# Start-up of the first QKV weight chunk: the high-part conversion shared between the Scalar and Vector engines, and the order of high and low weight products in `first_chunk`

A Trainium2 kernel in raw Bass, reviewed for correctness before it was run.

## The reference

~~~python
import jax, jax.numpy as jnp
from jax import lax
import numpy as np
D_MODEL = 1024
BATCH = 1
SEQ = 256
DEPTH = 2
N_MIXERS = 2
NORM_EPS = 1e-6
GDN_K_HEADS = 8
GDN_V_HEADS = 16
GDN_HEAD_K = 128
GDN_HEAD_V = 128
GDN_CONV = 4
GDN_CHUNK = 64
GDN_QK = GDN_K_HEADS * GDN_HEAD_K
GDN_V = GDN_V_HEADS * GDN_HEAD_V
GDN_CONV_DIM = 2 * GDN_QK + GDN_V
GDN_PROJ = GDN_CONV_DIM + GDN_V + 2 * GDN_V_HEADS
SC_WIDTH = 2 * D_MODEL
SC_CONV = 3
SC_PROJ = 4 * SC_WIDTH
N_GDN_LAYERS = (DEPTH + 1) // 2
N_SC_LAYERS = DEPTH // 2
def rms_norm(x, w):
    xf = x.astype(jnp.float32)
    y = xf * lax.rsqrt(jnp.mean(xf * xf, axis=-1, keepdims=True) + NORM_EPS)
    return y * w.astype(jnp.float32)
def l2_normalize(x):
    xf = x.astype(jnp.float32)
    return xf * lax.rsqrt(jnp.sum(xf * xf, axis=-1, keepdims=True) + NORM_EPS)
def causal_depthwise_conv(x, w):
    width = w.shape[0]
    t = x.shape[1]
    xp = jnp.pad(x, ((0, 0), (width - 1, 0), (0, 0)))
    return sum(w[j] * xp[:, j:j + t] for j in range(width))
def chunked_gated_delta_rule(q, k, v, g, beta):
    b, h, t, dk = q.shape
    dv = v.shape[-1]
    c = GDN_CHUNK
    n = t // c
    q = q * (dk ** -0.5)
    kb = k * beta[..., None]
    vb = v * beta[..., None]
    q, k, kb = [a.reshape(b, h, n, c, dk) for a in (q, k, kb)]
    vb = vb.reshape(b, h, n, c, dv)
    g = jnp.cumsum(g.reshape(b, h, n, c), axis=-1)
    incl = jnp.tril(jnp.ones((c, c), dtype=bool))
    strict = jnp.tril(jnp.ones((c, c), dtype=bool), k=-1)
    diff = g[..., :, None] - g[..., None, :]
    decay = jnp.where(incl, jnp.exp(jnp.where(incl, diff, 0.0)), 0.0)
    a_mat = jnp.where(strict, jnp.einsum('bhnid,bhnjd->bhnij', kb, k) * decay, 0.0)
    ia = a_mat + jnp.eye(c, dtype=a_mat.dtype)
    u = lax.linalg.triangular_solve(ia, vb, left_side=True, lower=True, unit_diagonal=True)
    w = lax.linalg.triangular_solve(ia, kb * jnp.exp(g)[..., None], left_side=True, lower=True,
                                    unit_diagonal=True)
    qk = jnp.where(incl, jnp.einsum('bhnid,bhnjd->bhnij', q, k) * decay, 0.0)
    q_dec = q * jnp.exp(g)[..., None]
    g_last = g[..., -1]
    k_dec = k * jnp.exp(g_last[..., None] - g)[..., None]
    state_decay = jnp.exp(g_last)
    def step(s, xs):
        q_c, k_c, u_c, w_c, qk_c, sd_c = xs
        v_new = u_c - jnp.einsum('bhck,bhkv->bhcv', w_c, s)
        o_c = jnp.einsum('bhck,bhkv->bhcv', q_c, s) + jnp.einsum('bhij,bhjv->bhiv', qk_c, v_new)
        s = s * sd_c[..., None, None] + jnp.einsum('bhck,bhcv->bhkv', k_c, v_new)
        return s, o_c
    xs = tuple(jnp.moveaxis(a, 2, 0) for a in (q_dec, k_dec, u, w, qk, state_decay))
    s0 = jnp.zeros((b, h, dk, dv), dtype=jnp.float32)
    _, o = lax.scan(step, s0, xs)
    return jnp.moveaxis(o, 0, 2).reshape(b, h, t, dv)
def gated_deltanet_mixer(h, w_in, conv_w, a_log, dt_bias, norm_w, w_out):
    bsz, t, _ = h.shape
    proj = h @ w_in
    qkv, z, b_logit, a_logit = jnp.split(
        proj, [GDN_CONV_DIM, GDN_CONV_DIM + GDN_V, GDN_CONV_DIM + GDN_V + GDN_V_HEADS], axis=-1)
    qkv = jax.nn.silu(causal_depthwise_conv(qkv, conv_w))
    q, k, v = jnp.split(qkv, [GDN_QK, 2 * GDN_QK], axis=-1)
    rep = GDN_V_HEADS // GDN_K_HEADS
    q = jnp.repeat(l2_normalize(q.reshape(bsz, t, GDN_K_HEADS, GDN_HEAD_K)), rep, axis=2)
    k = jnp.repeat(l2_normalize(k.reshape(bsz, t, GDN_K_HEADS, GDN_HEAD_K)), rep, axis=2)
    v = v.reshape(bsz, t, GDN_V_HEADS, GDN_HEAD_V).astype(jnp.float32)
    beta = jax.nn.sigmoid(b_logit.astype(jnp.float32))
    g = -jnp.exp(a_log.astype(jnp.float32)) * jax.nn.softplus(
        a_logit.astype(jnp.float32) + dt_bias.astype(jnp.float32))
    to_bht = lambda a: jnp.swapaxes(a, 1, 2)
    o = chunked_gated_delta_rule(to_bht(q), to_bht(k), to_bht(v), to_bht(g), to_bht(beta))
    o = jnp.swapaxes(o, 1, 2)
    gate = jax.nn.silu(z.reshape(bsz, t, GDN_V_HEADS, GDN_HEAD_V).astype(jnp.float32))
    o = rms_norm(o, norm_w) * gate
    return o.reshape(bsz, t, GDN_V).astype(h.dtype) @ w_out
def short_conv_mixer(h, w_in, conv_w, w_out):
    u, b_gate, c_gate, z = jnp.split(h @ w_in, 4, axis=-1)
    y = b_gate * causal_depthwise_conv(c_gate * u, conv_w)
    return (y * jax.nn.silu(z)) @ w_out
def first_inputs(seed: int = 0) -> dict:
    key = jax.random.key(seed)
    ks = jax.random.split(key, 12)
    f32 = jnp.float32
    x = jax.random.normal(ks[0], (BATCH, SEQ, D_MODEL), f32)
    pre_norm_w = 1.0 + 0.05 * jax.random.normal(ks[1], (DEPTH, D_MODEL), f32)
    post_norm_w = 1.0 + 0.05 * jax.random.normal(ks[2], (DEPTH, D_MODEL), f32)
    gdn_w_in = jax.random.normal(ks[3], (N_GDN_LAYERS, D_MODEL, GDN_PROJ), f32) * D_MODEL ** -0.5
    gdn_conv_w = jax.random.normal(ks[4], (N_GDN_LAYERS, GDN_CONV, GDN_CONV_DIM), f32) * GDN_CONV ** -0.5
    gdn_A_log = jnp.log(jax.random.uniform(ks[5], (N_GDN_LAYERS, GDN_V_HEADS), f32, 1.0, 16.0))
    dt = jnp.exp(jax.random.uniform(ks[6], (N_GDN_LAYERS, GDN_V_HEADS), f32,
                                    float(np.log(1e-3)), float(np.log(1e-1))))
    gdn_dt_bias = dt + jnp.log(-jnp.expm1(-dt))
    gdn_norm_w = 1.0 + 0.05 * jax.random.normal(ks[7], (N_GDN_LAYERS, GDN_HEAD_V), f32)
    gdn_w_out = jax.random.normal(ks[8], (N_GDN_LAYERS, GDN_V, D_MODEL), f32) * GDN_V ** -0.5
    sc_w_in = jax.random.normal(ks[9], (N_SC_LAYERS, D_MODEL, SC_PROJ), f32) * D_MODEL ** -0.5
    sc_conv_w = jax.random.normal(ks[10], (N_SC_LAYERS, SC_CONV, SC_WIDTH), f32) * SC_CONV ** -0.5
    sc_w_out = jax.random.normal(ks[11], (N_SC_LAYERS, SC_WIDTH, D_MODEL), f32) * SC_WIDTH ** -0.5
    return {"x": x, "pre_norm_w": pre_norm_w, "post_norm_w": post_norm_w,
            "gdn_w_in": gdn_w_in, "gdn_conv_w": gdn_conv_w, "gdn_A_log": gdn_A_log,
            "gdn_dt_bias": gdn_dt_bias, "gdn_norm_w": gdn_norm_w, "gdn_w_out": gdn_w_out,
            "sc_w_in": sc_w_in, "sc_conv_w": sc_conv_w, "sc_w_out": sc_w_out}
def first_block(x, pre_norm_w, post_norm_w, gdn_w_in, gdn_conv_w, gdn_A_log, gdn_dt_bias, gdn_norm_w,
              gdn_w_out, sc_w_in, sc_conv_w, sc_w_out):
    for i in range(DEPTH):
        h = rms_norm(x, pre_norm_w[i]).astype(x.dtype)
        j = i // N_MIXERS
        if i % N_MIXERS == 0:
            y = gated_deltanet_mixer(h, gdn_w_in[j], gdn_conv_w[j], gdn_A_log[j], gdn_dt_bias[j],
                                     gdn_norm_w[j], gdn_w_out[j])
        else:
            y = short_conv_mixer(h, sc_w_in[j], sc_conv_w[j], sc_w_out[j])
        x = x + rms_norm(y, post_norm_w[i]).astype(x.dtype)
    return x
DEPTH_2 = 1
RET_HEADS = D_MODEL // 256
RET_QK_DIM = D_MODEL
RET_V_DIM = 2 * D_MODEL
RET_HEAD_QK = RET_QK_DIM // RET_HEADS
RET_HEAD_V = RET_V_DIM // RET_HEADS
RET_CHUNK = 128
ROPE_BASE = 10000.0
GN_EPS = 1e-5
CONV_DIM = D_MODEL
CONV_WIDTH = 31
LN_EPS = 1e-5
RMS_EPS = 1e-6
IN_SPLITS = (RET_QK_DIM, RET_QK_DIM, RET_V_DIM, RET_V_DIM, CONV_DIM, CONV_DIM, CONV_DIM, D_MODEL, D_MODEL)
IN_WIDTH = sum(IN_SPLITS)
def rmsnorm(x, g):
    xf = x.astype(jnp.float32)
    y = xf * lax.rsqrt(jnp.mean(xf * xf, axis=-1, keepdims=True) + RMS_EPS)
    return (y * g.astype(jnp.float32)).astype(x.dtype)
def layernorm(x, g, b):
    xf = x.astype(jnp.float32)
    mu = jnp.mean(xf, axis=-1, keepdims=True)
    var = jnp.mean(jnp.square(xf - mu), axis=-1, keepdims=True)
    y = (xf - mu) * lax.rsqrt(var + LN_EPS)
    return (y * g.astype(jnp.float32) + b.astype(jnp.float32)).astype(x.dtype)
def head_groupnorm(o):
    of = o.astype(jnp.float32)
    mu = jnp.mean(of, axis=-1, keepdims=True)
    var = jnp.mean(jnp.square(of - mu), axis=-1, keepdims=True)
    return (of - mu) * lax.rsqrt(var + GN_EPS)
def rotary(t, positions):
    dh = t.shape[-1]
    half = dh // 2
    inv_freq = ROPE_BASE ** (-jnp.arange(half, dtype=jnp.float32) / half)
    ang = positions.astype(jnp.float32)[..., None] * inv_freq
    cos = jnp.cos(ang)[:, :, None, :]
    sin = jnp.sin(ang)[:, :, None, :]
    t1, t2 = t[..., :half], t[..., half:]
    return jnp.concatenate([t1 * cos - t2 * sin, t1 * sin + t2 * cos], axis=-1)
def retention_chunkwise(q, k, v):
    B, S, H, dk = q.shape
    dv = v.shape[-1]
    C = RET_CHUNK
    N = S // C
    log_g = jnp.log1p(-jnp.exp2(-5.0 - jnp.arange(H, dtype=jnp.float32)))
    idx = jnp.arange(C, dtype=jnp.float32)
    diff = idx[:, None] - idx[None, :]
    causal = diff >= 0
    decay_mask = jnp.where(causal, jnp.exp(log_g[:, None, None] * jnp.where(causal, diff, 0.0)), 0.0)
    xi = jnp.exp(log_g[:, None] * (idx + 1.0))
    zeta = jnp.exp(log_g[:, None] * (C - 1.0 - idx))
    g_chunk = jnp.exp(log_g * C)
    def to_chunks(t):
        return t.reshape(B, N, C, H, t.shape[-1]).transpose(1, 0, 3, 2, 4)
    def step(state, inp):
        qc, kc, vc = inp
        scores = jnp.einsum('bhid,bhjd->bhij', qc, kc) * decay_mask[None]
        inner = jnp.einsum('bhij,bhje->bhie', scores, vc)
        cross = jnp.einsum('bhid,bhde->bhie', qc, state) * xi[None, :, :, None]
        new_state = state * g_chunk[None, :, None, None] + jnp.einsum(
            'bhjd,bhje->bhde', kc * zeta[None, :, :, None], vc)
        return new_state, inner + cross
    state0 = jnp.zeros((B, H, dk, dv), jnp.float32)
    _, o = lax.scan(step, state0, (to_chunks(q), to_chunks(k), to_chunks(v)))
    return o.transpose(1, 0, 3, 2, 4).reshape(B, S, H, dv)
def causal_depthwise_conv_2(u, w, b):
    out = lax.conv_general_dilated(
        u, w[:, None, :].astype(u.dtype), window_strides=(1,),
        padding=[(CONV_WIDTH - 1, 0)],
        dimension_numbers=('NWC', 'WIO', 'NWC'),
        feature_group_count=u.shape[-1])
    return out + b.astype(u.dtype)
def second_inputs(seed: int = 0) -> dict:
    key = jax.random.key(seed)
    ks = jax.random.split(key, 16)
    f32 = jnp.float32
    x = jax.random.normal(ks[0], (BATCH, SEQ, D_MODEL), f32)
    c = jax.random.normal(ks[1], (BATCH, D_MODEL), f32)
    offsets = jax.random.randint(ks[2], (BATCH, 1), 0, 4096, dtype=jnp.int32)
    positions = offsets + jnp.arange(SEQ, dtype=jnp.int32)[None, :]
    w_ada = jax.random.normal(ks[3], (DEPTH_2, D_MODEL, 3 * D_MODEL), f32) * (0.1 * D_MODEL ** -0.5)
    b_ada = jax.random.normal(ks[4], (DEPTH_2, 3 * D_MODEL), f32) * 0.02
    pre_norm_g = 1.0 + 0.05 * jax.random.normal(ks[5], (DEPTH_2, D_MODEL), f32)
    w_in = jax.random.normal(ks[6], (DEPTH_2, D_MODEL, IN_WIDTH), f32) * D_MODEL ** -0.5
    conv_w = jax.random.normal(ks[7], (DEPTH_2, CONV_WIDTH, CONV_DIM), f32) * CONV_WIDTH ** -0.5
    conv_b = jax.random.normal(ks[8], (DEPTH_2, CONV_DIM), f32) * 0.02
    conv_ln_g = 1.0 + 0.05 * jax.random.normal(ks[9], (DEPTH_2, CONV_DIM), f32)
    conv_ln_b = jax.random.normal(ks[10], (DEPTH_2, CONV_DIM), f32) * 0.02
    w_ret_out = jax.random.normal(ks[11], (DEPTH_2, RET_V_DIM, D_MODEL), f32) * RET_V_DIM ** -0.5
    w_conv_out = jax.random.normal(ks[12], (DEPTH_2, CONV_DIM, D_MODEL), f32) * CONV_DIM ** -0.5
    w_out = jax.random.normal(ks[13], (DEPTH_2, D_MODEL, D_MODEL), f32) * D_MODEL ** -0.5
    post_norm_g = 1.0 + 0.05 * jax.random.normal(ks[14], (DEPTH_2, D_MODEL), f32)
    return {"x": x, "c": c, "positions": positions, "w_ada": w_ada, "b_ada": b_ada,
            "pre_norm_g": pre_norm_g, "w_in": w_in, "conv_w": conv_w, "conv_b": conv_b,
            "conv_ln_g": conv_ln_g, "conv_ln_b": conv_ln_b, "w_ret_out": w_ret_out,
            "w_conv_out": w_conv_out, "w_out": w_out, "post_norm_g": post_norm_g}
def second_block(x, c, positions, w_ada, b_ada, pre_norm_g, w_in, conv_w, conv_b,
              conv_ln_g, conv_ln_b, w_ret_out, w_conv_out, w_out, post_norm_g):
    B, S, _ = x.shape
    split_at = [int(v) for v in np.cumsum(IN_SPLITS)[:-1]]
    for l in range(DEPTH_2):
        mod = c @ w_ada[l] + b_ada[l]
        shift, scale, gate = jnp.split(mod, 3, axis=-1)
        h = rmsnorm(x, pre_norm_g[l]) * (1.0 + scale[:, None, :]) + shift[:, None, :]
        proj = h @ w_in[l]
        q, k, v, z_ret, u_val, u_gate, z_conv, g_a, g_b = jnp.split(proj, split_at, axis=-1)
        qh = rotary(q.reshape(B, S, RET_HEADS, RET_HEAD_QK).astype(jnp.float32), positions)
        kh = rotary(k.reshape(B, S, RET_HEADS, RET_HEAD_QK).astype(jnp.float32), positions) * RET_HEAD_QK ** -0.5
        vh = v.reshape(B, S, RET_HEADS, RET_HEAD_V).astype(jnp.float32)
        ret = head_groupnorm(retention_chunkwise(qh, kh, vh)).reshape(B, S, RET_V_DIM).astype(x.dtype)
        y_a = (ret * jax.nn.silu(z_ret)) @ w_ret_out[l]
        a = u_val * jax.nn.sigmoid(u_gate)
        a = causal_depthwise_conv_2(a, conv_w[l], conv_b[l])
        a = jax.nn.silu(layernorm(a, conv_ln_g[l], conv_ln_b[l]))
        y_b = (a * jax.nn.silu(z_conv)) @ w_conv_out[l]
        merged = jax.nn.sigmoid(g_a) * y_a + jax.nn.sigmoid(g_b) * y_b
        y = merged @ w_out[l]
        x = x + gate[:, None, :] * rmsnorm(y, post_norm_g[l])
    return x
def setup_inputs(seed=0):
    out = dict(first_inputs(seed))
    for name, value in second_inputs(seed + 1).items():
        if name != "x":
            out[name + "_2"] = value
    return out
def reference(
    x, pre_norm_w, post_norm_w, gdn_w_in, gdn_conv_w, gdn_A_log, gdn_dt_bias, gdn_norm_w,
    gdn_w_out, sc_w_in, sc_conv_w, sc_w_out, c_2, positions_2, w_ada_2, b_ada_2, pre_norm_g_2,
    w_in_2, conv_w_2, conv_b_2, conv_ln_g_2, conv_ln_b_2, w_ret_out_2, w_conv_out_2, w_out_2,
    post_norm_g_2,
):
    x = first_block(
        x, pre_norm_w, post_norm_w, gdn_w_in, gdn_conv_w, gdn_A_log, gdn_dt_bias, gdn_norm_w,
        gdn_w_out, sc_w_in, sc_conv_w, sc_w_out,
    )
    return second_block(
        x, c_2, positions_2, w_ada_2, b_ada_2, pre_norm_g_2, w_in_2, conv_w_2, conv_b_2,
        conv_ln_g_2, conv_ln_b_2, w_ret_out_2, w_conv_out_2, w_out_2, post_norm_g_2,
    )
_drawn_inputs = setup_inputs
def setup_inputs(seed=0):
    import zlib
    import numpy as np
    out = dict(_drawn_inputs(seed))
    spreads = {}
    factors = {'b_ada_2': 4.65,
     'pre_norm_g_2': 8.0,
     'conv_b_2': 23.637,
     'conv_ln_g_2': 8.0,
     'conv_ln_b_2': 42.948,
     'post_norm_g_2': 8.0}
    for name, (base, spread) in spreads.items():
        noise = np.random.default_rng([zlib.crc32(name.encode()), seed]).standard_normal(out[name].shape)
        drawn = base * np.exp(spread * noise) if base else spread * noise
        out[name] = __import__('jax').numpy.asarray(drawn.astype(out[name].dtype))
    for name, factor in factors.items():
        out[name] = (out[name] * factor).astype(out[name].dtype)
    return out
~~~

## The kernel before

This version passed the check below.

Parts that the change does not touch are left out, as marked.

~~~python
import math
from contextlib import ExitStack
import numpy as np
import concourse.bass as bass
from concourse import mybir
F32 = mybir.dt.float32
F32R = mybir.dt.float32r
I32 = mybir.dt.int32
ACT = mybir.ActivationFunctionType
ALU = mybir.AluOpType
AX_X = mybir.AxisListType.X
P = 128
SEQ = 256
NT = SEQ // P
D = 1024
KT = D // P
KH2 = KT // 2
ROPE_BASE = 10000.0
RMS_EPS = 1e-6
NORM_EPS = 1e-5
VH, KH = 16, 8
HD = 128
GQK, GV = KH * HD, VH * HD
GCONV = 4
GQKV = 2 * GQK + GV
SCW = 2 * D
SCONV = 3
RH, RDK, RDV = 4, 256, 512
CW = 31
CPAD = CW - 1
HG = 4
NPAIR = VH // HG
NLEV = 7
BS = 32
SQ_ROWS = 24
NB = P // BS
QKV = [4, 5, 6, 7, 0, 1, 2, 3] + list(range(8, 16))
GROUPS = [(0, 0), (1, 0), (0, 1), (1, 1), (2, 0), (3, 0), (2, 1), (3, 1)]
STAGE1 = [4, 6, 8, 10]
ROUNDS = STAGE1[-1] + 8
OUT_FROM = ROUNDS - 6
Z_AHEAD = 7
OUT_SPLITS = [(0, 0, 1), (2, 1, 0), (OUT_FROM, 1, 1), (OUT_FROM + 3, 2, 0), (OUT_FROM + 4, 2, 1), (OUT_FROM + 5, 3, 0)]
CC = 256
RING = 4
PHASES = [("qkv", 16), ("z", 8), ("gdn_out", 8), ("sc_in", 32), ("sc_out", 8), ("glu", 8), ("qk", 8), ("v", 8),
          ("zret", 8), ("zconv", 4), ("gates", 8), ("ret_out", 8), ("conv_out", 4), ("w_out", 4)]
ORDER = [name for name, _ in PHASES]
READ_BY = {name: "act" if name in ("z", "v", "zret", "zconv", "gates") else "dve" for name in ORDER}
DEEP = ("gdn_out", "sc_out", "ret_out")
CW2 = 2 * CC
OUT_PIECES = 2
HANDED = [name for before, name in zip(ORDER, ORDER[1:]) if READ_BY[name] != READ_BY[before]]
FIRST = {}
COUNT = dict(PHASES)
# ... lines 56 to 59 left out
CHUNKS = _g
ADA = 3
assert COUNT["sc_in"] == 4 * KT
MOD_PARTS = ADA * (KT + 1) + 2 * ADA + 1
C_ID, C_ONE, C_LOW, C_FLOOR, C_M0, C_M0T, C_MASK = 0, 1, 2, 3, 4, 5, 6
NCONST = C_MASK + NLEV - 1
KEYS = {6: (0, 1), 7: (2,), 9: (3,), 10: (4,), 11: (5, 6), 12: (7,)}
BLOCKS_AT = (12, 14, 16, 17)
KEY_BANK = (5, 7, 4, 5, 7, 4, 5, 6)
FALLS = {7: (3,), 10: (6, 7)}
FALLS_V = {7: (0, 1, 2), 8: (4, 5)}
FALLS_ORDER = (0, 1, 2, 4, 5)
EXPS = {8: (0, 1, 2, 3), 11: (4, 5, 6, 7)}
MASKS = {8: (0, 1), 9: (2,), 10: (3,), 12: (4, 5), 13: (6, 7)}
KEPT = {11: (4,), 12: (5, 6), 13: (7,)}
LATE = 4
V_PRE, V_PRE2, V_BADA, V_CB, V_LG, V_LB, V_C, V_SC = 0, 16, 24, 48, 56, 64, 72, 80
ANGLE_STEPS = 12
E_LEAST = 0.5 * math.log(RMS_EPS) - 0.1
EYE, T_SIDE, S_BASE = 3, 4, 5
G_ROW = 32
def build(nc, x_in, pre_norm_w, post_norm_w, gdn_w_in, gdn_conv_w, gdn_A_log, gdn_dt_bias, gdn_norm_w, gdn_w_out,
# ... lines 82 to 84 left out
    with ctx:
        def sem(name):
            return ctx.enter_context(nc.semaphore(name))
        base = (nc.sbuf_base + 63) // 64 * 64
        fence = ctx.enter_context(nc.sbuf_tensor("fence", [P, (nc.sbuf_usable_end - base) // 64 * 16 - 16], F32))
# ... lines 90 to 102 left out
        K = 1024
# ... lines 104 to 142 left out
        G = at("G", o_ar + 32 * K, [P, VH, SEQ])
        kept = zo[:, :, 3 * CW2:4 * CW2].rearrange("p t (u e n) -> p t u e n", u=2, e=2)
        PT = at("PT", o_ar + 48 * K, [P, NT, VH, P])
# ... lines 146 to 151 left out
        LT = at("LT", o_yT, [P, NT, VH, P])
# ... lines 153 to 157 left out
        S = [qkvT[:, 0:VH, 0:P], S1[:, :, :]]
# ... lines 159 to 200 left out
        psum = ctx.enter_context(nc.psum_tensor("psum", [P, 8, 512], F32))
        def bank(b, inner=SEQ):
            return psum[:, b, :].rearrange("p (a n) -> p a n", n=inner)
        raw_ready = [sem(f"raw_ready{s}") for s in range(RING)]
        hi_ready, lo_ready = sem("hi_ready"), sem("lo_ready")
        half_done = sem("half_done")
        bank_free = sem("bank_free")
# ... lines 208 to 217 left out
            sem(n) for n in ("turned", "hx_ready", "hhi_ready", "h_ready"))
        y_ready, post_rstd = sem("y_ready"), sem("post_rstd")
        x_ready = sem("x_ready")
        out_done = sem("out_done")
        y_squared, first_done = sem("y_squared"), sem("first_done")
        post_std, pre_std, o_std, gn_std = (
            sem(n) for n in ("post_std", "pre_std", "o_std", "gn_std"))
        taps_loaded = sem("taps_loaded")
        ident_loaded, gain_loaded = sem("ident_loaded"), sem("gain_loaded")
        lnss_ready, ngk_ready, nb_ready = sem("lnss_ready"), sem("ngk_ready"), sem("nb_ready")
        nbT_ready, blocks_out, turned_out, solve_loaded = (
            sem(n) for n in ("nbT_ready", "blocks_out", "turned_out", "solve_loaded"))
        tap0, tap_step, qkv_ready = sem("tap0"), sem("tap_step"), sem("qkv_ready")
        ba_hi_ready, ba_lo_ready, ba_done = sem("ba_hi_ready"), sem("ba_lo_ready"), sem("ba_done")
        beta_ready, gate_v, gate_a, g_ready = (
            sem(n) for n in ("beta_ready", "gate_v", "gate_a", "g_ready"))
        bg_turned, bgt_ready, eg_ready = sem("bg_turned"), sem("bgt_ready"), sem("eg_ready")
        sq_ready, l2_sum, epsq_ready = sem("sq_ready"), sem("l2_sum"), sem("epsq_ready")
        v_turned, vb_ready, k_turned, ktok_ready = (
            sem(n) for n in ("v_turned", "vb_ready", "k_turned", "ktok_ready"))
        grow_loaded, kq_ready, fall_ready, e_ready, lt_ready, pt_ready, masked = (
            sem(n) for n in ("grow_loaded", "kq_ready", "fall_ready", "e_ready", "lt_ready", "pt_ready", "masked"))
        filled = sem("filled")
        solve_step, tc_loaded = sem("solve_step"), sem("tc_loaded")
        half_loaded, quarter_hi, quarter_lo = sem("half_loaded"), sem("quarter_hi"), sem("quarter_lo")
        s_loaded = [sem(f"s_loaded{c}") for c in range(NT)]
        w5_done, z5_ready, t5_done, t5_ready = (
            sem(n) for n in ("w5_done", "z5_ready", "t5_done", "t5_ready"))
        w6_done, z6_ready, s6_done, s6_ready = (
            sem(n) for n in ("w6_done", "z6_ready", "s6_done", "s6_ready"))
        kdec_ready, u_done, u_ready, o0_done, s1_done, s1_ready = (
            sem(n) for n in ("kdec_ready", "u_done", "u_ready", "o0_done", "s1_done", "s1_ready"))
        ks_done, r_ready, qs_ready, vn_done, vn_ready, o1_done = (
            sem(n) for n in ("ks_done", "r_ready", "qs_ready", "vn_done", "vn_ready", "o1_done"))
        oa_ready, ob_ready, osqa_ready, osqb_ready, o_var = (
            sem(n) for n in ("oa_ready", "ob_ready", "osqa_ready", "osqb_ready", "o_var"))
        o_rstd, og_ready = sem("o_rstd"), sem("og_ready")
        yT_turned, yhi_ready, y_op_ready = sem("yT_turned"), sem("yhi_ready"), sem("y_op_ready")
        sc_cu_ready, sc_act, sc_step = sem("sc_cu_ready"), sem("sc_act"), sem("sc_step")
        mod_done, mod_ready, gain2_ready = sem("mod_done"), sem("mod_ready"), sem("gain2_ready")
        glu_ready, ang_step, fall_v_ready, trig_ready = (
            sem(n) for n in ("glu_ready", "ang_step", "fall_v_ready", "trig_ready"))
        rp_step = sem("rp_step")
        sco_done, st_ready, ro_done, gn_step, gn_ready = (
            sem(n) for n in ("sco_done", "st_ready", "ro_done", "gn_step", "gn_ready"))
        rg_ready = sem("rg_ready")
        ln_sum_step = sem("ln_sum_step")
        cv_step, mean_done, xc_ready, a2_ready, var_done, ln_step = (
            sem(n) for n in ("cv_step", "mean_done", "xc_ready", "a2_ready", "var_done", "ln_step"))
# ... lines 267 to 276 left out
        l_dram = nc.dram_tensor("l_scratch", (NT * VH * step_h,), F32, kind="Internal").ap()
        t_dram = nc.dram_tensor("t_scratch", (P, BS * BS), F32, kind="Internal").ap()
        s_dram = nc.dram_tensor("s_scratch", (P, BS * BS), F32, kind="Internal").ap()
        nb_dram = nc.dram_tensor("nb_scratch", (P, BS), F32, kind="Internal").ap()
        g_dram = nc.dram_tensor("g_scratch", (VH, SEQ), F32, kind="Internal").ap()
# ... lines 282 to 298 left out
        def _(sp):
# ... lines 300 to 303 left out
            def chunk(g, slot, src, wait=True):
                if wait:
                    sp.wait_ge(lo_ready, g * 2 - 2 * (RING - 1))
                o = raw[slot][:, :, :] if src.shape[-1] == CC else wide(raw[slot])
                sp.dma_start(o, src).then_inc(raw_ready[slot], 16)
# ... lines 309 to 333 left out
            def qkv_cols(c):
                return cols(gdn_w_in[0], 0, QKV[c] * CC)
            sp.dma_start(raw[0][:, 0:KH2, :], qkv_cols(0)[:, 0:KH2, :]).then_inc(half_loaded, 16)
            sp.dma_start(vecs[:, 0, :], gdn_conv_w[0].rearrange("j (n p) -> (j n) p", p=P)).then_inc(taps_loaded, 16)
            sp.dma_start(raw[0][:, KH2:KT, :], qkv_cols(0)[:, KH2:KT, :]).then_inc(raw_ready[0], 16)
            chunk(1, 1, qkv_cols(1), wait=False)
            chunk(2, 2, qkv_cols(2), wait=False)
# ... lines 341 to 430 left out
            phase("zret", two_pieces(win, o_zr), of=wide_cols)
            phase("zconv", lambda i, j: (win, 0, o_zc + j * CC))
            phase("gates", two_pieces(win, o_g), of=wide_cols)
            phase("ret_out", four_pieces(w_ret_out_2[0]), of=wide_cols)
            phase("conv_out", two_pieces(w_conv_out_2[0], 0), of=wide_cols)
            phase("w_out", lambda i, j: (w_out_2[0], j // 2 * (KH2 * P), j % 2 * CW2), of=wide_cols)
            for t in range(NT):
                for q in range(OUT_PIECES):
                    c = slice(q * D // OUT_PIECES, (q + 1) * D // OUT_PIECES)
                    sp.wait_ge(x_ready, (2 * NT + t) * OUT_PIECES + q + 1)
                    sp.dma_start(out[0, t * P:(t + 1) * P, c], x[:, t, c]).then_inc(out_done, 16)
            sp.wait_ge(out_done, 16 * NT * OUT_PIECES)
        VECS, SMALL = 16 * 9, 16 * 5
        @block.tensor
        def _(pe):
            def product(o, l_hi, l_lo, r_hi, r_lo, start, stop):
                pe.matmul(o, l_hi, r_hi, start=start, stop=False, skip_group_check=True)
                pe.matmul(o, l_hi, r_lo, start=False, stop=False, skip_group_check=True)
                return pe.matmul(o, l_lo, r_hi, start=False, stop=stop, skip_group_check=True)
            def first_chunk(g, n, o_hi, o_lo, apart):
                pe.wait_ge(bank_free, g + 1)
                for h in range(2):
                    s = g % 2 * 2 + h
                    if g == 0 and h == 0:
                        pe.wait_ge(quarter_lo, 1)
                    else:
                        pe.wait_ge(lo_ready, 2 * g + h + 1)
                    for k in range(h * KH2, (h + 1) * KH2):
                        if g == 0 and k == 2:
                            pe.wait_ge(lo_ready, 1)
                        pe.wait_ge(hhi_ready, KT * n + k + 1)
                        for m in range(2):
                            mine = slice(m * P, (m + 1) * P)
                            pe.matmul(o_hi[:, m, :], w_hi[s][:, k % KH2, mine], hT_hi[:, k, :], start=k == 0 and (m == 0 or apart), stop=False,
                                      skip_group_check=True)
                            pe.matmul(o_hi[:, m, :], w_lo[s][:, k % KH2, mine], hT_hi[:, k, :], start=False, stop=False, skip_group_check=True)
                    for k in range(h * KH2, (h + 1) * KH2):
                        if k % 2 == 0:
                            pe.wait_ge(h_ready, KT // 2 * n + k // 2 + 1)
                        for m in range(2):
                            mine = slice(m * P, (m + 1) * P)
                            mm = pe.matmul(o_lo[:, m, :], w_hi[s][:, k % KH2, mine], hT_lo[:, k, :], start=False, stop=k == KT - 1, skip_group_check=True)
                    mm.then_inc(half_done, 1)
            def chunk(i, g0, j, a_hi, a_lo):
                o = bank(j)
                pe.wait_ge(bank_free, i * 4 + (g0 + j + 1))
                for h in range(2):
                    s = j % 2 * 2 + h
                    pe.wait_ge(hi_ready, i * 8 + (2 * (g0 + j) + h + 1))
                    for m in range(2):
                        mine = slice(m * P, (m + 1) * P)
                        for k in range(KH2):
                            ka = h * KH2 + k
                            pe.matmul(o[:, m, :], w_hi[s][:, k, mine], a_hi[:, ka, :], start=m == 0 and ka == 0, stop=False, skip_group_check=True)
                            pe.matmul(o[:, m, :], w_hi[s][:, k, mine], a_lo[:, ka, :], start=False, stop=False, skip_group_check=True)
                    pe.wait_ge(lo_ready, i * 8 + (2 * (g0 + j) + h + 1))
                    for m in range(2):
                        mine = slice(m * P, (m + 1) * P)
                        for k in range(KH2):
                            ka = h * KH2 + k
                            mm = pe.matmul(o[:, m, :], w_lo[s][:, k, mine], a_hi[:, ka, :], start=False, stop=ka == KT - 1, skip_group_check=True)
                    mm.then_inc(half_done, 1)
            def chunk_apart(i, g0, j):
                pe.wait_ge(bank_free, i * 4 + (g0 + j + 1))
                for h in range(2):
                    s = j % 2 * 2 + h
                    pe.wait_ge(lo_ready, i * 8 + (2 * (g0 + j) + h + 1))
                    for m in range(2):
                        o, mine = psum[:, 2 * j + m, :], slice(m * P, (m + 1) * P)
                        for k in range(KH2):
                            pe.matmul(o, w_hi[s][:, k, mine], hT[:, h * KH2 + k, :, :], start=h == 0 and k == 0, stop=False, skip_group_check=True)
                    for m in range(2):
                        o, mine = psum[:, 2 * j + m, 0:SEQ], slice(m * P, (m + 1) * P)
                        for k in range(KH2):
                            ka = h * KH2 + k
                            mm = pe.matmul(o, w_lo[s][:, k, mine], hT_hi[:, ka, :], start=False, stop=ka == KT - 1, skip_group_check=True)
                    mm.then_inc(half_done, 1)
            def wide_hi(g, h, m, b, a_hi, a_lo, k, start):
                s, mine = g % 2 * 2 + h, slice(m * P, (m + 1) * P)
                for e in range(2):
                    ka = k + 2 * h + e
# ... lines 512 to 519 left out
            def wide_half(g, h, b, a_hi, a_lo, k, start, stop, operand=None):
                if operand is not None:
                    pe.wait_ge(operand[0], operand[1] + k // 2 + h + 1)
                pe.wait_ge(hi_ready, 2 * g + h + 1)
                for m in range(NT):
                    wide_hi(g, h, m, b, a_hi, a_lo, k, start)
                pe.wait_ge(lo_ready, 2 * g + h + 1)
                for m in range(NT):
                    mm = wide_lo(g, h, m, b, a_hi, k, stop)
                mm.then_inc(half_done, 1)
            def wide_last(g, b, a_hi, a_lo, k, operand=None):
                for m in range(NT):
                    for h in range(2):
                        if m == 0:
                            if operand is not None:
                                pe.wait_ge(operand[0], operand[1] + k // 2 + h + 1)
                            pe.wait_ge(hi_ready, 2 * g + h + 1)
                        wide_hi(g, h, m, b, a_hi, a_lo, k, False)
                        if m == 0:
                            pe.wait_ge(lo_ready, 2 * g + h + 1)
                        mm = wide_lo(g, h, m, b, a_hi, k, True)
                        if m:
# ... lines 542 to 784 left out
            for r in range(ROUNDS):
                if r < 8:
                    level5_w(r)
                if r < 4:
                    g, h, m = FIRST["z"] + Z_AHEAD, r // 2, r % 2
                    pe.wait_ge(lo_ready, 2 * g + h + 1)
                    wide_hi(g, h, m, 4, hT_hi, hT_lo, KH2, False)
                    mm = wide_lo(g, h, m, 4, hT_hi, KH2, True)
# ... lines 793 to 907 left out
        def _(act):
            def split_hi(g0, i, j, h):
# ... lines 910 to 914 left out
                act.wait_ge(half_done, i * 8 + (2 * (g0 + j) + h + 1))
                act.activation(w_hi[j % 2 * 2 + h][:, :, :], raw[slot][:, h * KH2:(h + 1) * KH2, :], ACT.Copy).then_inc(hi_ready, 1)
            def split_ahead(g0, i, j):
                split_hi(g0, i, j + 1, 1)
# ... lines 919 to 937 left out
                    loop(act, COUNT[name] // 4, step)
            def x_square(n, t, q):
                c = slice(q * CW2, (q + 1) * CW2)
                if n == 0:
                    act.wait_ge(x_loaded[t], 16)
                else:
                    act.wait_ge(x_ready, (NT * (n - 1) + t) * OUT_PIECES + q + 1)
                act.activation(junk[:, t, c], x[:, t, c], ACT.Square, scale=D ** -0.5, accum_out=ss[:, 2 * t + q:2 * t + q + 1]).then_inc(pre_ss, 1)
            def x_root(n, t):
                act.wait_ge(pre_ss, (NT * n + t) * 2 + 2)
                act.wait_ge(pre_rstd, (NT * n + t) * 2 + 1)
                act.activation(ms[:, t:t + 1], ss[:, 2 * t + 1:2 * t + 2], ACT.Sqrt, bias=part[:, t:t + 1]).then_inc(pre_std, 1)
            def pre_norm(n, gain, shift=None):
                if n == 0:
                    for t in range(NT):
                        act.wait_ge(x_loaded[t], 16)
                        act.activation(junk[:, t, 0:CW2], x[:, t, 0:CW2], ACT.Square, scale=D ** -0.5, accum_out=ss[:, t:t + 1]).then_inc(pre_ss, 2)
                        act.wait_ge(pre_ss, 2 * t + 2)
                        act.wait_ge(pre_rstd, 2 * t + 1)
                        act.activation(ms[:, t:t + 1], ss[:, t:t + 1], ACT.Sqrt, bias=part[:, t:t + 1]).then_inc(pre_std, 1)
                    act.wait_ge(small_turned, 1)
                    act.activation(gain1[:, :], psum[:, 2, 0:2 * KT], ACT.Copy).then_inc(small_ready, 1)
                    act.wait_ge(half_loaded, 16)
                    act.wait_ge(half_done, 1)
                    for q, done in ((0, quarter_hi), (1, hi_ready)):
                        two = slice(2 * q, 2 * q + 2)
                        act.activation(w_hi[0][:, two, :], raw[0][:, two, :], ACT.Copy).then_inc(done, 1)
                    act.wait_ge(small_ready, 1)
                if n == 2:
                    act.wait_ge(mod_ready, 1)
                    act.wait_ge(gain2_ready, 1)
                for kp in range(KT // 2):
                    act.wait_ge(turned, KT // 2 * n + kp + 1)
                    for k in (2 * kp, 2 * kp + 1):
                        if shift is None:
                            act.activation(hT_hi[:, k, :], bank(4 + kp)[:, k % 2, :], ACT.Copy, scale=gain(k)).then_inc(hhi_ready, 1)
                        else:
                            act.activation(hT_hi[:, k, :], bank(4 + kp)[:, k % 2, :], ACT.Identity, scale=gain(k), bias=shift(k)).then_inc(hhi_ready, 1)
                    if shift is not None and kp == KT // 2 - 1:
                        for k in (2 * kp, 2 * kp + 1):
                            act.activation(hx[:, k, :], bank(4 + kp)[:, k % 2, :], ACT.Identity, scale=gain(k), bias=shift(k)).then_inc(hhi_ready, 1)
                    if n == 0 and kp == KT // 4 - 1:
                        act.wait_ge(raw_ready[0], 16)
                        split_hi(0, 0, 0, 1)
                if n == 0:
                    split_hi(0, 0, 1, 0)
            def y_square(n, b, block, t):
                return act.activation(junk[:, t, block * CW2:(block + 1) * CW2], psum[:, b + t, :], ACT.Square, scale=D ** -0.5,
                                      accum_out=yss[:, t, block:block + 1])
            def y_root(t):
                return act.activation(ms[:, 2 + t:3 + t], yss[:, t, 1:2], ACT.Sqrt, bias=part[:, 2 + t:3 + t]).then_inc(post_std, 1)
# ... lines 989 to 1044 left out
            def keep_scores(n):
                act.wait_ge(kq_ready, n + 1)
                kq = psum[:, KEY_BANK[n], :].rearrange("p (e s n) -> p e s n", e=2, s=2)
                act.activation(kept[:, (n - LATE) // 2, (n - LATE) % 2, :, :], kq[:, :, 0, :], ACT.Copy).then_inc(e_ready, 1)
            def silu(c):
                act.wait_ge(bank_free, 4 + c + 1)
# ... lines 1051 to 1058 left out
            for c in range(COUNT["qkv"]):
# ... lines 1060 to 1074 left out
                if c == 11:
                    act.wait_ge(small_turned, 4)
                    act.activation(nbT[:, :], psum[0:NT * VH, 6, 0:P], ACT.Copy).then_inc(nbT_ready, 1)
                if c == 3:
                    act.wait_ge(small_loaded, SMALL)
# ... lines 1080 to 1094 left out
                if c == 1:
                    act.wait_ge(ba_loaded, 32)
                    act.activation(ba_hi[:, :, :], ba_raw[:, :, :], ACT.Copy).then_inc(ba_hi_ready, 1)
                if c:
                    silu(c - 1)
# ... lines 1100 to 1104 left out
            def beside_z(i, j, done):
# ... lines 1106 to 1119 left out
                if c == 0:
                    for n in range(2):
                        act.wait_ge(k_turned, n + 1)
                        act.activation(ktok[:, HG * n:HG * (n + 1), :], bank(5 + n, P), ACT.Copy).then_inc(ktok_ready, 1)
            chunks("z", beside_z, unroll=True, upto=Z_AHEAD)
            def level5(n):
# ... lines 1126 to 1133 left out
            def level6(n):
                p, c = GROUPS[n]
                act.wait_ge(s6_done, n + 1)
                act.activation(S[c][0:2 * BS, HG * p:HG * (p + 1), 2 * BS:P], bank(3, 2 * BS)[0:2 * BS, 0:HG, :], ACT.Copy).then_inc(s6_ready, 1)
            def apply(p, stage):
                b0, b1 = (bank(b - 2 * (p % 2), P) for b in (6, 7))
                if stage == 1:
                    act.wait_ge(u_done, p + 1)
                    act.activation(U[:, :, :], b0, ACT.Copy).then_inc(u_ready, 1)
                if stage == 2:
                    act.wait_ge(o0_done, p + 1)
# ... lines 1145 to 1147 left out
                    act.wait_ge(s1_done, p + 1)
                    act.activation(s1[:, :, :], b0, ACT.Copy).then_inc(s1_ready, 1)
                if stage == 3:
                    act.wait_ge(qs_done, p + 1)
# ... lines 1152 to 1157 left out
                if stage == 4:
                    act.wait_ge(vn_done, p + 1)
                    act.activation(V[:, :, :], b0, ACT.Copy).then_inc(vn_ready, 1)
                if stage == 5:
                    act.wait_ge(o1_ready, p + 1)
# ... lines 1163 to 1169 left out
            def turn_y(q):
                for kp in (2 * q, 2 * q + 1):
                    act.wait_ge(yT_turned, kp + 1)
                    act.activation(yT_hi[:, 2 * kp:2 * kp + 2, :], bank(2 + kp % 2), ACT.Copy, scale=nw_col[:, :]).then_inc(yhi_ready, 1)
            for r in range(ROUNDS):
                if r == 4:
# ... lines 1176 to 1198 left out
            def sc_each(i, j, done):
# ... lines 1200 to 1207 left out
                act.wait_ge(bank_free, i * 4 + (4 + g + j - 1))
                act.activation(sc_part[:, j % 2, :, :], psum[:, 2 * j:2 * j + 2, SEQ:2 * SEQ], ACT.Copy).then_inc(sc_act, 1)
                if j == 3:
                    act.wait_ge(bank_free, i * 4 + (4 + g + 4))
                    act.activation(sc_z[:, :, :], sc_zs[:, :, :], ACT.Silu).then_inc(sc_act, 1)
                    act.wait_ge(sc_step, i * 6 + 6)
                    act.activation(yT_hi[:, bass.ds(i * 2, 2), :], sc_yz[:, :, :], ACT.Copy).then_inc(yhi_ready, 1)
            chunks("sc_in", sc_each)
            halves = y_norm(1, "sc_out")
# ... lines 1217 to 1267 left out
            def split_two(q):
                for kp in (2 * q, 2 * q + 1):
                    if kp < NT * RH // 2:
                        act.wait_ge(rg_ready, NT * kp + 1)
                    act.wait_ge(yT_turned, KT + kp + 1)
                    act.activation(yT_hi[:, 2 * kp:2 * kp + 2, :], bank(4 + kp % 4), ACT.Copy).then_inc(yhi_ready, 1)
            chunks("zconv", turned_pairs, unroll=True)
            gates = tokens_out(gab, ACT.Sigmoid)
            chunks("gates", gates, unroll=True)
            def layer_norm(i, j, done):
# ... lines 1278 to 1291 left out
                if c in (5, 6):
                    for q in range(2 * (c - 5), 2 * (c - 4)):
                        pair = slice(2 * q, 2 * q + 2)
                        act.wait_ge(lnz_ready, q + 1)
                        act.activation(cT_hi[:, pair, :], cv[:, pair, :], ACT.Copy).then_inc(chi_ready, 1)
            chunks("ret_out", layer_norm, unroll=True)
            act.activation(warm[:, 1:2], eps_r[:, :], ACT.Sqrt)
            def merged_hi(b):
                for q in (2 * b, 2 * b + 1):
                    act.wait_ge(mg_turned, q + 1)
                    act.activation(hT_hi[:, 2 * q:2 * q + 2, :], bank(4 + q), ACT.Copy).then_inc(mhi_ready, 1)
            def first_merged(j):
                if j == 3:
# ... lines 1305 to 1311 left out
        def _(pool):
# ... lines 1313 to 1320 left out
            def mask(n):
                p, c = n // NT, n % NT
                mine = PT[:, c, HG * p:HG * (p + 1), :]
                pool.wait_ge(pt_ready, n + 1)
                pool.tensor_tensor(mine, mine, heads(keep[:, :], HG), ALU.mult).then_inc(masked, 1)
            for n in range(LATE):
                mask(n)
# ... lines 1328 to 1331 left out
            pool.memset(S[0], 0.0).then_inc(filled, 1)
            pool.wait_ge(lo_ready, 2 * (FIRST["z"] + 7))
            pool.memset(S[1], 0.0).then_inc(filled, 1)
            pool.wait_ge(eg_ready, 1)
# ... lines 1336 to 1366 left out
        def _(dve):
            def part_lo(o, whole, hi):
                return dve.tensor_tensor(o, whole, hi.bitcast(F32), ALU.subtract)
            def split_lo(g0, i, j, h):
                if isinstance(i, int) and g0 + 4 * i + j >= CHUNKS:
                    return
                s = j % 2 * 2 + h
                dve.wait_ge(hi_ready, i * 8 + (2 * (g0 + j) + h + 1))
                part_lo(w_lo[s][:, :, :], raw[j % RING][:, h * KH2:(h + 1) * KH2, :], w_hi[s][:, :, :]).then_inc(lo_ready, 1)
            def chunks(name, each=None, unroll=False, before_last=None, ahead=0, held=0, upto=None, lead=None, sooner=None):
                g0 = FIRST[name]
# ... lines 1378 to 1405 left out
                dve.reciprocal(rstd[:, t:t + 1], ms[:, t:t + 1]).then_inc(pre_rstd, 1)
            def normed(n, t):
                dve.wait_ge(pre_rstd, (NT * n + t) * 2 + 2)
                for q in range(2):
                    c = slice(q * CW2, (q + 1) * CW2)
                    dve.tensor_scalar(xn[:, t, c], x[:, t, c], rstd[:, t:t + 1], None, ALU.mult).then_inc(xn_ready, 1)
            def pre_norm(n, gain, shift=None, between=None):
                if n == 0:
                    def part_first(t):
                        dve.wait_ge(x_loaded[t], 16)
                        dve.tensor_tensor_reduce(junk[:, t, CW2:D], x[:, t, CW2:D], x[:, t, CW2:D], 1.0 / D, RMS_EPS, ALU.mult, ALU.add,
                                                 part[:, t:t + 1]).then_inc(pre_rstd, 1)
                    def normed_half(t, q):
                        dve.wait_ge(pre_rstd, 2 * t + 2)
                        c = slice(q * CW2, (q + 1) * CW2)
                        dve.tensor_scalar(xn[:, t, c], x[:, t, c], rstd[:, t:t + 1], None, ALU.mult).then_inc(xn_ready, 1)
                    part_first(0)
                    x_rstd(0, 0)
                    normed_half(0, 0)
                    part_first(1)
                    normed_half(0, 1)
                    x_rstd(0, 1)
                    for q in range(2):
                        normed_half(1, q)
                    dve.wait_ge(quarter_hi, 1)
                    part_lo(w_lo[0][:, 0:2, :], raw[0][:, 0:2, :], w_hi[0][:, 0:2, :]).then_inc(quarter_lo, 1)
                    dve.wait_ge(hi_ready, 1)
                    part_lo(w_lo[0][:, 2:KH2, :], raw[0][:, 2:KH2, :], w_hi[0][:, 2:KH2, :]).then_inc(lo_ready, 1)
                    dve.wait_ge(small_ready, 1)
                def shifted(kp):
                    for k in (2 * kp, 2 * kp + 1):
                        i = dve.tensor_scalar(hx[:, k, :], bank(4 + kp)[:, k % 2, :], gain(k), shift(k), ALU.mult, ALU.add)
                    i.then_inc(hx_ready, 1)
                for kp in range(KT // 2):
                    dve.wait_ge(hhi_ready, KT * n + 2 * kp + 2)
                    if shift is not None:
                        if kp < KT // 2 - 1:
                            shifted(kp)
                            dve.wait_ge(hx_ready, kp + 1)
                        else:
                            dve.wait_ge(hhi_ready, KT * n + KT + 2)
                        pair = slice(2 * kp, 2 * kp + 2)
                        i = part_lo(hT_lo[:, pair, :], hx[:, pair, :], hT_hi[:, pair, :])
                    else:
                        for k in (2 * kp, 2 * kp + 1):
                            i = dve.scalar_tensor_tensor(out=hT_lo[:, k, :], in0=bank(4 + kp)[:, k % 2, :], scalar=gain(k),
                                                         in1=hT_hi[:, k, :].bitcast(F32), op0=ALU.mult, op1=ALU.subtract)
                    i.then_inc(h_ready, 1)
                    if n == 0 and kp == KT // 4 - 1:
                        split_lo(0, 0, 0, 1)
                if n == 0:
                    between()
# ... lines 1458 to 1536 left out
            def products(n):
# ... lines 1538 to 1542 left out
                def both(s):
                    return kq[:, :, s, :].rearrange("p e (h n) -> p e h n", h=1).to_broadcast([P, 2, 2, P])
                dve.tensor_tensor(theirs, mine, both(1), ALU.mult).then_inc(lt_ready, 1)
                if n < LATE:
                    dve.wait_ge(lt_ready, n + 1)
                    dve.tensor_tensor(mine, mine, both(0), ALU.mult).then_inc(pt_ready, 1)
            def late_product(n):
                p, c = n // NT, n % NT
# ... lines 1551 to 1553 left out
                q = kept[:, (n - LATE) // 2, (n - LATE) % 2, :, :].rearrange("p e (h n) -> p e h n", h=1).to_broadcast([P, 2, 2, P])
                dve.tensor_tensor(mine, mine, q, ALU.mult).then_inc(pt_ready, 1)
            for c in range(COUNT["qkv"]):
                if c == 6:
# ... lines 1558 to 1569 left out
                if c == 2:
                    dve.wait_ge(ba_hi_ready, 1)
                    part_lo(ba_lo[:, :, :], ba_raw[:, :, :], ba_hi[:, :, :]).then_inc(ba_lo_ready, 1)
                split_lo(0, 0, c + 1, 1)
                for n in FALLS_V.get(c, ()):
# ... lines 1575 to 1604 left out
            def solve_op(j, second):
# ... lines 1606 to 1610 left out
                if not second:
                    col = L3[:, j, j + 1:BS].rearrange("p (r c) -> p r c", c=1).to_broadcast([P, n, m])
                    row_j = T3[:, j:j + 1, 0:m].to_broadcast([P, n, m])
                    dve.tensor_tensor(mine, col, row_j, ALU.mult).then_inc(solve_step, 1)
                else:
                    dve.tensor_tensor(T3[:, j + 1:BS, 0:m], T3[:, j + 1:BS, 0:m], mine, ALU.add).then_inc(solve_step, 1)
            solve_ops = [(j, second) for j in range(BS - 1) for second in (0, 1)]
            def solve_share(n):
# ... lines 1619 to 1731 left out
            def sc_each(i, j, done):
# ... lines 1733 to 1758 left out
                if j == 3:
# ... lines 1760 to 1765 left out
                    pair = bass.ds(i * 2, 2)
                    part_lo(yT_lo[:, pair, :], sc_yz[:, :, :], yT_hi[:, pair, :]).then_inc(y_op_ready, 1)
            dve.wait_ge(small_ready, 3)
            chunks("sc_in", sc_each)
# ... lines 1770 to 1904 left out
            def split_two(q):
                for kp in (2 * q, 2 * q + 1):
                    pair = slice(2 * kp, 2 * kp + 2)
                    dve.wait_ge(yhi_ready, 2 * KT + kp + 1)
                    part_lo(yT_lo[:, pair, :], bank(4 + kp % 4), yT_hi[:, pair, :]).then_inc(y_op_ready, 1)
            chunks("zconv", turned_pairs, unroll=True)
            mean, inv = (lnm[:, s, :].rearrange("p (a n) -> p a n", a=1).to_broadcast([P, 2, SEQ]) for s in range(2))
# ... lines 1912 to 1916 left out
            def layer_norm(i, j, done):
# ... lines 1918 to 1938 left out
                if c in (6, 7):
                    for q in range(2 * (c - 6), 2 * (c - 5)):
                        pair = pairs[q]
                        dve.wait_ge(chi_ready, q + 1)
                        part_lo(cT_lo[:, pair, :], cv[:, pair, :], cT_hi[:, pair, :]).then_inc(cop_ready, 1)
                if j == 3:
                    dve.wait_ge(half_done, done)
# ... lines 1946 to 1948 left out
            def merged_lo(b):
                for q in (2 * b, 2 * b + 1):
                    pair = slice(2 * q, 2 * q + 2)
                    dve.wait_ge(mhi_ready, q + 1)
                    part_lo(hT_lo[:, pair, :], bank(4 + q), hT_hi[:, pair, :]).then_inc(mop_ready, 1)
            def first_merged(j):
                if j == 3:
# ... lines 1956 to 1970 left out
_INS = ["x", "pre_norm_w", "post_norm_w", "gdn_w_in", "gdn_conv_w", "gdn_A_log", "gdn_dt_bias", "gdn_norm_w",
# ... lines 1972 to 2000 left out
def kernel(**inputs):
# ... lines 2002 to 2009 left out
    for name, a in given:
        arrays[f"in_{name}_dram"] = a
        args.append(nc.dram_tensor(f"in_{name}_dram", a.shape, _mybir.dt.from_np(a.dtype), kind="ExternalInput").ap())
    out = nc.dram_tensor("out_0_dram", (1, SEQ, D), F32, kind="ExternalOutput").ap()
# ... lines 2014 to 2017 left out
~~~

## The change

The first weight chunk should reach the tensor engine sooner. The scalar engine now converts only the first two K-tiles of the first half of `raw[0]`. The vector engine converts the other two with a `tensor_copy` while the scalar engine is busy, then makes the whole low part in one subtraction. `first_chunk` runs all products of `w_hi` and `hT_hi` of a half as soon as the high part exists and takes the `w_lo` products afterwards, so it no longer waits for the low part at the start and `quarter_lo` is dropped.

~~~diff
--- before.py
+++ after.py
@@ -238,9 +238,9 @@
         grow_loaded, kq_ready, fall_ready, e_ready, lt_ready, pt_ready, masked = (
             sem(n) for n in ("grow_loaded", "kq_ready", "fall_ready", "e_ready", "lt_ready", "pt_ready", "masked"))
         filled = sem("filled")
         solve_step, tc_loaded = sem("solve_step"), sem("tc_loaded")
-        half_loaded, quarter_hi, quarter_lo = sem("half_loaded"), sem("quarter_hi"), sem("quarter_lo")
+        half_loaded, quarter_hi = sem("half_loaded"), sem("quarter_hi")
         s_loaded = [sem(f"s_loaded{c}") for c in range(NT)]
         w5_done, z5_ready, t5_done, t5_ready = (
             sem(n) for n in ("w5_done", "z5_ready", "t5_done", "t5_ready"))
         w6_done, z6_ready, s6_done, s6_ready = (
@@ -451,19 +451,23 @@
                 pe.wait_ge(bank_free, g + 1)
                 for h in range(2):
                     s = g % 2 * 2 + h
                     if g == 0 and h == 0:
-                        pe.wait_ge(quarter_lo, 1)
+                        pe.wait_ge(quarter_hi, 1)
                     else:
-                        pe.wait_ge(lo_ready, 2 * g + h + 1)
+                        pe.wait_ge(hi_ready, 2 * g + h + 1)
                     for k in range(h * KH2, (h + 1) * KH2):
                         if g == 0 and k == 2:
-                            pe.wait_ge(lo_ready, 1)
+                            pe.wait_ge(hi_ready, 1)
                         pe.wait_ge(hhi_ready, KT * n + k + 1)
                         for m in range(2):
                             mine = slice(m * P, (m + 1) * P)
                             pe.matmul(o_hi[:, m, :], w_hi[s][:, k % KH2, mine], hT_hi[:, k, :], start=k == 0 and (m == 0 or apart), stop=False,
                                       skip_group_check=True)
+                    pe.wait_ge(lo_ready, 2 * g + h + 1)
+                    for k in range(h * KH2, (h + 1) * KH2):
+                        for m in range(2):
+                            mine = slice(m * P, (m + 1) * P)
                             pe.matmul(o_hi[:, m, :], w_lo[s][:, k % KH2, mine], hT_hi[:, k, :], start=False, stop=False, skip_group_check=True)
                     for k in range(h * KH2, (h + 1) * KH2):
                         if k % 2 == 0:
                             pe.wait_ge(h_ready, KT // 2 * n + k // 2 + 1)
@@ -958,11 +962,9 @@
                     act.wait_ge(small_turned, 1)
                     act.activation(gain1[:, :], psum[:, 2, 0:2 * KT], ACT.Copy).then_inc(small_ready, 1)
                     act.wait_ge(half_loaded, 16)
                     act.wait_ge(half_done, 1)
-                    for q, done in ((0, quarter_hi), (1, hi_ready)):
-                        two = slice(2 * q, 2 * q + 2)
-                        act.activation(w_hi[0][:, two, :], raw[0][:, two, :], ACT.Copy).then_inc(done, 1)
+                    act.activation(w_hi[0][:, 0:2, :], raw[0][:, 0:2, :], ACT.Copy).then_inc(quarter_hi, 1)
                     act.wait_ge(small_ready, 1)
                 if n == 2:
                     act.wait_ge(mod_ready, 1)
                     act.wait_ge(gain2_ready, 1)
@@ -1426,12 +1428,13 @@
                     normed_half(0, 1)
                     x_rstd(0, 1)
                     for q in range(2):
                         normed_half(1, q)
+                    dve.wait_ge(half_loaded, 16)
+                    dve.tensor_copy(w_hi[0][:, 2:KH2, :], raw[0][:, 2:KH2, :]).then_inc(hi_ready, 1)
                     dve.wait_ge(quarter_hi, 1)
-                    part_lo(w_lo[0][:, 0:2, :], raw[0][:, 0:2, :], w_hi[0][:, 0:2, :]).then_inc(quarter_lo, 1)
                     dve.wait_ge(hi_ready, 1)
-                    part_lo(w_lo[0][:, 2:KH2, :], raw[0][:, 2:KH2, :], w_hi[0][:, 2:KH2, :]).then_inc(lo_ready, 1)
+                    part_lo(w_lo[0][:, :, :], raw[0][:, 0:KH2, :], w_hi[0][:, :, :]).then_inc(lo_ready, 1)
                     dve.wait_ge(small_ready, 1)
                 def shifted(kp):
                     for k in (2 * kp, 2 * kp + 1):
                         i = dve.tensor_scalar(hx[:, k, :], bank(4 + kp)[:, k % 2, :], gain(k), shift(k), ALU.mult, ALU.add)
~~~

## The check

The check is the build for the chip, then a run in the instruction-level simulator with its race detector on. The run must end, and the outputs must be finite and agree with the reference within bounds. The ways it can end:

A. it passes
B. a data race: two accesses to the same memory (SBUF, PSUM or DRAM) that nothing orders, a PSUM bank conflict among them
C. a semaphore race: a wait that different increments can meet, or an increment or clear that is not ordered with a wait and can change what the wait sees
D. deadlock or hang: instructions wait on each other for ever, whether the build finds the cycle, the simulator stops, or the run times out
E. NaN or inf turns up in an output or on the way
F. wrong values: finite, but they differ from the reference by more than the check allows
G. a read of memory that was never written or still holds another tile's data, or an access out of bounds
H. the build refuses the kernel: no space, an operand or instruction that the hardware rules do not allow, or a check of the builder such as low-precision accumulation
I. the chip stops the program with an error

## The review, before the run

**`hi_ready`, the riskiest place.** Every increment of this semaphore in the code shown used to come from the scalar engine, so its values followed one program order. Now the first increment comes from the vector engine: `dve.tensor_copy(w_hi[0][:, 2:KH2, :], ...).then_inc(hi_ready, 1)`. The next comes from the scalar engine, in `split_hi(0, 0, 0, 1)` after `kp == 1`.

What orders the scalar increment after the vector one? Before it the scalar engine waits for:
- `half_loaded` and `raw_ready[0]`, which are DMAs;
- `half_done` 1 and 2, which must be start-up credit, since chunk 0 waits for them before its own products exist;
- `small_ready` 1, its own increment;
- `turned` 1 and 2, from the tensor engine.

`turned` depends on `xn_ready`, and the vector engine raises that in `normed_half`, ahead of the copy in its program. Even if the transposes wait for all four `xn_ready` increments, they do not wait for the copy. No visible chain runs from the copy to the scalar engine's increment.

Two waits ask for value 1: `pe.wait_ge(hi_ready, 1)` at `g == 0 and k == 2`, and `dve.wait_ge(hi_ready, 1)` before `part_lo`. Either increment can meet them. If the scalar engine came first, the tensor engine would read `w_hi[0][:, 2:4]` before it was written. The tensor engine's earlier waits there (`quarter_hi`, `hhi_ready` 1 and 2) do not cover the copy.

By likely timing the copy wins. It moves 512 fp32 elements per partition right after `normed_half(1, 1)`. The scalar engine first has four 256-wide activations and then a 1024-wide one. The values would therefore probably be right, but a detector that reasons by ordering should still object. The `HANDED` list suggests that changes of reading engine get deliberate treatment elsewhere; nothing comparable is visible here.

**Waits for 2 or more.** Vector `split_lo(0, 0, 0, 1)` needs 2 and the copy gives only one count, so the scalar half must be among them. The tensor wait for half 1 follows `lo_ready >= 1`, which implies the copy. The tensor wait is safe. The total count is unchanged: one increment moved engine.

**`half_done` before writing `w_hi[0]`.** The scalar engine kept `act.wait_ge(half_done, 1)`; the vector copy has no such wait. If the start-up credit also guards an early user of that memory, the copy races with it. The hidden lines do not settle this. `part_lo` is covered through `quarter_hi`.

**`raw[0]`.** The copy waits for `half_loaded`, which covers `raw[0][:, 0:KH2, :]`. Refill by chunk 4 waits for `lo_ready >= 2`, after all readers. Safe.

**`w_hi[0]` and `w_lo[0]` reuse.** Chunk 2 waits for `half_done >= 5`, after chunk 0's first half, which itself waited for `lo_ready`. Safe.

**Same-engine read after write.** The Trainium skill's VectorE page says that back-to-back vector instructions need a semaphore for a dependent read. The wait on `hi_ready` is meant for this and has the ambiguity above.

**PSUM.** The clearing matmul is still the first `w_hi` product of each bank. The `w_lo` and `hT_lo` products follow with `start=False`, and only the summation order changes. `stop` stays on the last `o_lo` product. Safe.

**Deadlock.** The copy adds only a wait for a DMA. `quarter_hi` needs the same earlier events as before. The tensor engine's `lo_ready` waits move later, and no visible code still uses `quarter_lo`. No cycle found.

**Shapes, dtype, numerics.** `w_hi[0][:, 2:KH2, :]` and `raw[0][:, 2:KH2, :]` both have two K-tiles of `CC` columns, and the full `part_lo` has `KH2` on all operands. The vector engine already writes the `w_lo` matmul operands, so a rounded output from it is not new. The low part is computed against the `w_hi` actually stored, so a rounding difference is compensated.

Least trust: the shared `hi_ready` count at value 1.

A 0.16, B 0.11, C 0.66, D 0.02, E 0.01, F 0.01, G 0.01, H 0.02, I 0.00

Forecast: C

## The result

The version failed with a semaphore race.

~~~text
SemaphoreRace: Activation (I-5724) increments semaphore 104:hi_ready from 1 to 2 and is not ordered after DVE (I-7090)'s wait for it >= 1, which can be met by DVE (I-7087) (incremented it to 1) and also by this update: on hardware the wait may pass after either.
~~~

## The repair

A later version passed the same check. Against the failing version:

~~~diff
--- before.py
+++ after.py
@@ -974,18 +974,19 @@
                         if shift is None:
                             act.activation(hT_hi[:, k, :], bank(4 + kp)[:, k % 2, :], ACT.Copy, scale=gain(k)).then_inc(hhi_ready, 1)
                         else:
                             act.activation(hT_hi[:, k, :], bank(4 + kp)[:, k % 2, :], ACT.Identity, scale=gain(k), bias=shift(k)).then_inc(hhi_ready, 1)
                     if shift is not None and kp == KT // 2 - 1:
                         for k in (2 * kp, 2 * kp + 1):
                             act.activation(hx[:, k, :], bank(4 + kp)[:, k % 2, :], ACT.Identity, scale=gain(k), bias=shift(k)).then_inc(hhi_ready, 1)
                     if n == 0 and kp == KT // 4 - 1:
                         act.wait_ge(raw_ready[0], 16)
+                        act.wait_ge(hi_ready, 1)
                         split_hi(0, 0, 0, 1)
                 if n == 0:
                     split_hi(0, 0, 1, 0)
             def y_square(n, b, block, t):
                 return act.activation(junk[:, t, block * CW2:(block + 1) * CW2], psum[:, b + t, :], ACT.Square, scale=D ** -0.5,
                                       accum_out=yss[:, t, block:block + 1])
             def y_root(t):
                 return act.activation(ms[:, 2 + t:3 + t], yss[:, t, 1:2], ACT.Sqrt, bias=part[:, 2 + t:3 + t]).then_inc(post_std, 1)
             def y_norm(n, name):
~~~

## Why

**The fault.** Before the change, the scalar engine made the first increments of `hi_ready`: the loop `for q, done in ((0, quarter_hi), (1, hi_ready))` gave 1, and `split_hi(0, 0, 0, 1)` gave 2. One engine's program order fixed which write each value stood for.

The change moved the first increment to the vector engine: `dve.tensor_copy(w_hi[0][:, 2:KH2, :], raw[0][:, 2:KH2, :]).then_inc(hi_ready, 1)`. The scalar engine now increments only `quarter_hi` there, so its first `hi_ready` increment is the one in `split_hi(0, 0, 0, 1)`.

Two waits mean "K-tiles 2 and 3 are converted" by value 1: `dve.wait_ge(hi_ready, 1)` before `part_lo`, which was there before the change, and `pe.wait_ge(hi_ready, 1)` at `k == 2`, which the change put in place of a wait on `lo_ready`.

Before its increment the scalar engine waits, in the lines shown, for `x_loaded`, `pre_ss`, `pre_rstd`, `small_turned`, `half_loaded`, `half_done`, `small_ready`, `turned` and `raw_ready[0]`. The vector engine's `pre_rstd` increments for this step and its `xn_ready` increments in `normed_half` precede the copy in the vector program. Nothing visible leads from the copy to the scalar increment.

**The message.** I-7087 is the copy, the only vector increment of `hi_ready` in the lines shown. I-7090's wait for 1 matches the only vector wait shown with that value. I-5724 takes the count from 1 to 2, which by the count above is `split_hi(0, 0, 0, 1)`. In this run the copy came first, as "from 1 to 2" says. The detector objects because the other order was also allowed, and there the scalar increment would meet the wait.

**The repair.** `act.wait_ge(hi_ready, 1)` stands directly before `split_hi(0, 0, 0, 1)`. No earlier scalar instruction shown increments `hi_ready`, so of the increments shown only the copy can meet this wait. The scalar increment is then always the second, and value 1 means that the copy has finished, for the vector wait and for the tensor wait. This is a cure: the missing order now exists. It adds no cycle, since the copy needs `half_loaded` and vector work whose scalar inputs come earlier in the scalar program; the repaired version passed.

The rest of the change stays in the passing version: the removed `quarter_lo`, the merged `part_lo`, and the new order of products in `first_chunk`. Of these, the new order brought in the tensor wait for 1; the reported vector wait for 1 was there before.

**Not settled.** The message names only the vector wait. The tensor wait has the same ambiguity by reading, but no report on it is shown. What lets the copy write `w_hi[0]` without a `half_done` wait is in lines not printed; the repaired version passed with that unchanged.

## On a chip

It could do harm: if the scalar increment came first, `part_lo` or the tensor engine's matmuls could read K-tiles 2 and 3 of `w_hi[0]` before the copy had landed, and nothing shown says that a chip would report it. This rests on the code and on the Trainium skill's page "VectorE: DVE Perf Modes", where a dependent read by the next instruction on the same engine, with no semaphore between the two, was measured stale. In the run shown the copy came first, and nothing shown says whether a chip would ever reverse that.

## The review in hindsight

The review named the fault and the right letter. Two steps decided it. It noticed that the increments of `hi_ready` now come from two engines, and it went through the scalar engine's visible waits from `half_loaded` to `split_hi(0, 0, 0, 1)` to conclude: "No visible chain runs from the copy to the scalar engine's increment." It then found both waits with value 1 and said that "Either increment can meet them", which is what the message says of the vector one.

It also kept likely timing apart from ordering: it expected the copy to win and the values to be right, and still forecast the objection. The message's "from 1 to 2" agrees.

Its other suspicion, that the copy lacks a `half_done` wait, did not bear out: the passing version keeps the copy as it is. The review had marked that as open and gave B a small chance. Its list of scalar waits left out the earlier ones on `x_loaded`, `pre_ss`, `pre_rstd` and `small_turned`. Of these `pre_rstd` comes from the vector engine, whose increments of it for this step precede the copy, so the conclusion stands.

## What to carry to other kernels

When work that increments a counting semaphore moves to another engine, list every increment in order with its engine and check that each one is ordered after the one before it. An unchanged total does not prove this, because a wait for value v by itself covers a given set of v unit increments only if no other increment can arrive before all of them have. Where two engines share a count, let the later one wait for the earlier value before it increments, as the repair does, and check which increments can meet that wait too. A producer that finishes first in the run does not by that satisfy the detector.
